# A change to a kernel

A Trainium2 kernel in Tile. Each change is traced through the code before it is run; then its result is given, and at the end why.

## The inputs

From the reference program:

~~~python
D_MODEL = 1024
BATCH = 1
SEQ = 256
DEPTH = 2
N_MIXERS = 4
HEAD_DIM = 64
N_HEADS_GROUP = D_MODEL // (N_MIXERS * HEAD_DIM)
GROUP_WIDTH = N_HEADS_GROUP * HEAD_DIM
MIX_WIDTH = N_MIXERS * GROUP_WIDTH
Q_BLK = 128
GRID_W = 64
NA_ROWS = 8
NA_COLS = 16
DIFF_QK_DIM = HEAD_DIM // 2
DIL_PATTERNS = ((128, 1), (512, 4), (2048, 16))
MLA_Q_RANK = D_MODEL // 4
MLA_KV_RANK = D_MODEL // 8
MLA_NOPE = HEAD_DIM
MLA_ROPE = HEAD_DIM // 2
MLA_V = HEAD_DIM
ROPE_THETA = 10000.0
T5_BUCKETS = 32
T5_MAX_DIST = 1024
T5_HEADS = 2 * N_HEADS_GROUP
D_FF = ((8 * D_MODEL + 3 * 256 - 1) // (3 * 256)) * 256
IN_WIDTH = 9 * GROUP_WIDTH + MLA_Q_RANK + MLA_KV_RANK + MLA_ROPE
EPS = 1e-6
SB_HEADS = D_MODEL // HEAD_DIM
SW_Q_HEADS = D_MODEL // HEAD_DIM
SW_KV_HEADS = max(1, SW_Q_HEADS // 8)
SW_GROUP = SW_Q_HEADS // SW_KV_HEADS
SW_IN = (SW_Q_HEADS + 2 * SW_KV_HEADS) * HEAD_DIM
WINDOW = 128
BLOCK = 128
ROPE_THETA_2 = 500000.0
ROT_DIM = HEAD_DIM // 4
N_MIXERS_2 = 2
def setup_inputs(seed=0):
    out = dict(first_inputs(seed))
    for name, value in second_inputs(seed + 1).items():
        if name != "x":
            out[name + "_2"] = value
    return out
def setup_inputs(seed=0):
    import zlib
    import numpy as np
    out = dict(_drawn_inputs(seed))
    spreads = {}
    factors = {'na_rpb': 3.742,
     'mla_q_norm': 8.0,
     'mla_kv_norm': 5.839,
     'norm_gains_2': 2.668,
     'sw_q_gain_2': 8.0,
     'sw_k_gain_2': 8.0,
     'sw_sinks_2': 125.171}
    for name, (base, spread) in spreads.items():
        noise = np.random.default_rng([zlib.crc32(name.encode()), seed]).standard_normal(out[name].shape)
        drawn = base * np.exp(spread * noise) if base else spread * noise
        out[name] = __import__('jax').numpy.asarray(drawn.astype(out[name].dtype))
    for name, factor in factors.items():
        out[name] = (out[name] * factor).astype(out[name].dtype)
    return out
~~~

## The kernel

This version passes the check below. Parts that the changes do not touch are left out, as marked.

~~~python
import math
from contextlib import ExitStack
import numpy as np
import concourse.bass as bass
import concourse.tile as tile
from concourse import mybir
from concourse._compat import with_exitstack
F32 = mybir.dt.float32
F32R = mybir.dt.float32r
BF16 = mybir.dt.bfloat16
I32 = mybir.dt.int32
AF = mybir.ActivationFunctionType
ALU = mybir.AluOpType
PSUM = bass.MemoryType.PSUM
D = 1024
S = 256
DEPTH = 2
NF = 22
DFF = NF * 128
EPS = 1e-6
NEG = -1e30
STAGES = 99
UNITS_PER_CHUNK = 2
def weight_units():
    units = []
    def add(key, name, idx, k0, nk, c0, nc):
        units.append((key, name, idx, k0, nk, c0, nc))
    def ffn(tag, gate, up, down):
        def dn(f):
            add((tag, "d", f), down[0], down[1], f, 1, 0, D)
# ... lines 31 to 42 left out
    def qkv(tag, name, idx, qc, kc, vc, parts="vqk"):
        for part in parts:
            if part == "v":
                for j in range(2):
                    add((tag, "v", j), name, idx, 4 * j, 4, vc, 256)
            else:
                c = qc if part == "q" else kc
                for j in range(2):
                    add((tag, part, j), name, idx, 0, 8, c + 128 * j, 128)
# ... lines 52 to 64 left out
    for i in range(DEPTH):
        n = "ffn_w_gate_up_2"
        ffn(("ffn2", i, 0), (n, (i, 0), 0), (n, (i, 0), DFF), ("ffn_w_down_2", (i, 0)))
        if i == 0:
            for g, parts in ((0, "v"), (1, "v"), (0, "qk"), (1, "qk"), (2, "vqk"), (3, "vqk")):
                qkv(("sb", g), "sb_w_in_2", (0,), 256 * g, D + 256 * g, 2 * D + 256 * g, parts)
            for k in range(8):
                add((("sbo",), k), "sb_w_out_2", (0,), k, 1, 0, D)
        else:
            for g in (4, 0, 1, 2, 3):
                for j in range(2):
# ... lines 76 to 78 left out
        ffn(("ffn2", i, 1), (n, (i, 1), 0), (n, (i, 1), DFF), ("ffn_w_down_2", (i, 1)))
    return units
C_ID = 0
C_NA = C_ID + 128
C_SW = C_NA + 64
C_NU = C_SW + 384
C_FL = C_NU + 128
C_RQ = C_FL + 128
C_RK = C_RQ + 64
C_IF = C_RK + 64
C_END = C_IF + 8
C_SB = C_END
C_LC = C_SB + 384
C_ALL = C_LC + 384
R_QG = 0
R_KG = 64
R_SI = 128
R_LA = 144
R_MQ = R_LA + 256
R_MK = R_MQ + 512
R_SU = R_MK + 256
R_END = R_SU + 128
def constants():
    c = np.zeros((128, C_ALL), np.float32)
    p = np.arange(128)
    c[:, C_ID:C_ID + 128] = np.eye(128)
    col = np.arange(64)
    lo = np.clip(col - 8, 0, 48)
    ok = (col[None, :] >= lo[:, None]) & (col[None, :] < lo[:, None] + 16)
    c[:, C_NA:C_NA + 64] = np.where(np.concatenate([ok, ok]), 0.0, NEG)
    k = np.arange(256)
    q1 = 128 + p
    ok = (k[None, :] <= q1[:, None]) & (q1[:, None] - k[None, :] < 128)
    c[:, C_SW:C_SW + 256] = np.where(ok, 0.0, NEG)
    c[:, C_SW + 256:C_SW + 384] = np.where(p[None, :] <= p[:, None], 0.0, NEG)
    c[:, C_NU:C_NU + 128] = np.where(p[:, None] >= p[None, :], -1.0, 0.0)
    c[:, C_FL:C_FL + 128] = np.eye(128)[::-1]
    f = (10000.0 ** (-np.arange(16) / 16)).astype(np.float32)
    for i in range(2):
        ang = ((128 * i + p).astype(np.float32)[:, None] * f[None, :]).astype(np.float64)
        for base, sc in ((C_RQ, 96.0 ** -0.5), (C_RK, 1.0)):
            c[:, base + 32 * i:base + 32 * i + 16] = np.cos(ang) * sc
            c[:, base + 32 * i + 16:base + 32 * i + 32] = np.sin(ang) * sc
    off = np.abs(np.arange(384)[None, :] - 128 - p[:, None])
    n = (off <= 64).astype(int) + (off % 4 == 0) + (off % 16 == 0)
    c[:, C_LC:C_LC + 384] = np.where(n > 0, np.log(np.maximum(n, 1)), NEG)
    m = np.where(p[:, None] >= p[None, :], NEG, 0.0)
    c[:, C_SB:C_SB + 128] = m
    c[:, C_SB + 256:C_SB + 384] = m
    c[:, C_IF:C_IF + 8] = (500000.0 ** (-np.arange(8) / 8)).astype(np.float32)
    return c
def t5_buckets():
    rel = np.arange(-255, 256)
    n = np.abs(rel)
    large = 8 + (np.log(np.maximum(n, 1) / 8) / math.log(128) * 8).astype(np.int64)
    return np.where(rel > 0, 16, 0) + np.where(n < 8, n, np.minimum(large, 15))
def two_pi_parts():
    parts, rest = [], 2 * math.pi
    for _ in range(4):
        m, e = math.frexp(rest)
        part = math.ldexp(math.floor(m * 256), e - 8)
        parts.append(part)
        rest -= part
    parts.append(float(np.float32(rest)))
    return parts
@with_exitstack
def kernel_body(ctx: ExitStack, tc: tile.TileContext, x_in, wst, gains, rows, pos, rpb, t5, cst_in, out):
    nc = tc.nc
    PE, ACT, DVE, POOL = nc.tensor, nc.scalar, nc.vector, nc.gpsimd
    pc = ctx.enter_context(tc.tile_pool(name="const", bufs=1))
    wk = ctx.enter_context(tc.tile_pool(name="work", bufs=2))
    pp = ctx.enter_context(tc.tile_pool(name="psum", bufs=4, space=PSUM))
    units = weight_units()
    chunks = []
    at = 0
    slot = []
    for c0 in range(0, len(units), UNITS_PER_CHUNK):
        group = units[c0:c0 + UNITS_PER_CHUNK]
        o = 0
        for u in group:
            slot.append((len(chunks), o, u[4] * u[6]))
            o += u[4] * u[6]
        chunks.append((at, o))
        at += 128 * o
    index = {u[0]: n for n, u in enumerate(units)}
    raw = {}
    split = {}
    done = {"load": 0, "split": 0}
    held = [False]
    RAW_BUFS, W_BUFS, LIVE = 3, 7, 6
    def load_chunk(c):
        off, n = chunks[c]
        t = wk.tile([128, n], F32, name="raw", tag="raw", bufs=RAW_BUFS)
        nc.sync.dma_start(out=t, in_=wst[off:off + 128 * n].rearrange("(p n) -> p n", p=128))
        raw[c] = t
    def split_piece(n, engine):
        ch, o, w = slot[n]
        while done["load"] <= min(ch + RAW_BUFS - 1, len(chunks) - 1):
            load_chunk(done["load"])
            done["load"] += 1
        hi = wk.tile([128, w], F32R, name="wh", tag="wh", bufs=W_BUFS)
        lo = wk.tile([128, w], F32R, name="wl", tag="wl", bufs=W_BUFS)
        src = raw[ch][:, o:o + w]
        ACT.activation(out=hi, in_=src, func=AF.Copy)
        engine.tensor_tensor(out=lo, in0=src, in1=hi.bitcast(F32), op=ALU.subtract)
        split[n] = (hi, lo)
        if n + 1 == len(slot) or slot[n + 1][0] != ch:
            del raw[ch]
    def ahead(n, engine=None):
        while done["split"] <= min(n, len(units) - 1):
            split_piece(done["split"], engine or DVE)
            done["split"] += 1
    def unit(key):
        n = index[key]
        ahead(n)
        return split[n]
    def pump(live=None, engine=None):
        while not held[0] and len(split) < (live or LIVE) and done["split"] < len(units):
            ahead(done["split"], engine)
    def free(key):
        del split[index[key]]
        pump()
    cst = pc.tile([128, C_END], F32, name="cst")
    row = pc.tile([128, R_END], F32, name="row")
    x = pc.tile([128, 2, D], F32, name="x")
    hh = pc.tile([128, 2, 8, 128], F32R, name="hh")
    hl = pc.tile([128, 2, 8, 128], F32R, name="hl")
    ident = cst[:, C_ID:C_ID + 128]
    flip = cst[:, C_FL:C_FL + 128]
    mhalf = pc.tile([128, 8], F32, name="mhalf")
    maskb = pc.tile([128, 384], BF16, name="maskb")
    identb = pc.tile([128, 128], BF16, name="identb")
    bias_d = pc.tile([128, 4, 384], F32, name="bias_d")
    bias_c = pc.tile([128, 4, 384], F32, name="bias_c")
    lam = pc.tile([128, 2], F32, name="lam")
    rope = pc.tile([128, 2, 2, 8], F32, name="rope")
    def small(w, name):
        return wk.tile([128, w], F32, name=name, tag=name, bufs=3)
    def gbank(name):
        return pp.tile([128, 512], F32, name=name, tag="g", bufs=4)
    def dbank(name):
        return pp.tile([128, 512], F32, name=name, tag="d", bufs=4)
    def bc(ap, shape):
        return ap.to_broadcast(shape)
    def rsqrt_guess(v, w, div):
        h, y = small(8, "rh")[:, :w], small(8, "ry")[:, :w]
        POOL.tensor_tensor(out=y, in0=v, in1=mhalf[:, :w], op=ALU.pow)
        DVE.tensor_scalar(out=h, in0=v, scalar1=-0.5, scalar2=None, op0=ALU.mult)
        return y, h, div
    def rsqrt_step(y, h, div, w):
        t, z = small(8, "rt")[:, :w], small(8, "rz")[:, :w]
        f = div ** 0.5
        if w == 1:
            DVE.scalar_tensor_tensor(out=t, in0=y, scalar=h, in1=y, op0=ALU.mult, op1=ALU.mult)
        else:
            DVE.tensor_tensor(out=t, in0=y, in1=y, op=ALU.mult)
            DVE.tensor_tensor(out=t, in0=t, in1=h, op=ALU.mult)
        DVE.tensor_scalar(out=t, in0=t, scalar1=f, scalar2=1.5 * f, op0=ALU.mult, op1=ALU.add)
        DVE.tensor_tensor(out=z, in0=t, in1=y, op=ALU.mult)
        return z
    def rsqrt(v, w, div):
        return rsqrt_step(*rsqrt_guess(v, w, div), w)
    gain_t = {}
    gain_n = [0]
    def gains_to(n):
        while gain_n[0] <= min(n, 10):
            t = wk.tile([128, D], F32, name="gb", tag="gb", bufs=2)
            POOL.dma_start(out=t, in_=gains[gain_n[0]:gain_n[0] + 1, :].broadcast_to([128, D]))
            gain_t[gain_n[0]] = t
            gain_n[0] += 1
    def x_rstd(i):
        ss = small(2, "ss")
        for j in range(2):
            jk = wk.tile([128, 512], F32, name="junk", tag="t", bufs=3)
            ACT.activation(out=jk, in_=x[:, i, j * 512:(j + 1) * 512], func=AF.Square, accum_out=ss[:, j:j + 1])
        v = small(1, "sv")
        DVE.tensor_scalar(out=v, in0=ss[:, 0:1], scalar1=ss[:, 1:2], scalar2=EPS * D, op0=ALU.add, op1=ALU.add)
        return rsqrt(v, 1, D)
    xns = {}
    def norm_pre(n, i):
        r = x_rstd(i)
        for j in range(2):
            xn = wk.tile([128, 512], F32, name="xn", tag="p", bufs=3)
            sl = slice(j * 512, (j + 1) * 512)
            DVE.scalar_tensor_tensor(out=xn, in0=x[:, i, sl], scalar=r, in1=gain_t[n][:, sl], op0=ALU.mult, op1=ALU.mult)
            xns[i, j] = xn
        if i == 1:
            del gain_t[n]
            gains_to(n + 2)
    def norm_post(i):
        for j in range(2):
            xn = xns.pop((i, j))
            ps = gbank("tp")
            for k in range(4):
                PE.transpose(ps[:, k * 128:(k + 1) * 128], xn[:, k * 128:(k + 1) * 128], ident)
            hilo(ps, hh[:, i, 4 * j:4 * j + 4, :].rearrange("p k t -> p (k t)"),
                 hl[:, i, 4 * j:4 * j + 4, :].rearrange("p k t -> p (k t)"))
# ... lines 276 to 290 left out
    def residual(i, j, ps, scale=None):
        sl = slice(j * 512, (j + 1) * 512)
        if scale is None:
            DVE.tensor_tensor(out=x[:, i, sl], in0=ps, in1=x[:, i, sl], op=ALU.add)
        else:
            DVE.scalar_tensor_tensor(out=x[:, i, sl], in0=ps, scalar=scale, in1=x[:, i, sl], op0=ALU.mult, op1=ALU.add)
    def mm3(ps, lh, ll, rh, rl, first, last):
        PE.matmul(ps, lhsT=lh, rhs=rh, start=first, stop=False)
        PE.matmul(ps, lhsT=ll, rhs=rh, start=False, stop=False)
        PE.matmul(ps, lhsT=lh, rhs=rl, start=False, stop=last)
    def gemm_a(key, ps):
        wh, wl = unit(key)
        for k in range(8):
            sl = slice(k * 128, (k + 1) * 128)
            mm3(ps, wh[:, sl], wl[:, sl], hh[:, :, k, :], hl[:, :, k, :], k == 0, k == 7)
            if k == 3:
                yield
        free(key)
        yield
    def gemm_b(keys, outs, n, nk, tiles=(0, 1)):
        for i in tiles:
            for u, key in enumerate(keys):
                wh, wl = unit(key)
                for kk in range(nk):
                    k = u * nk + kk
                    sl = slice(kk * n, (kk + 1) * n)
                    mm3(outs[i], hh[:, i, k, :], hl[:, i, k, :], wh[:, sl], wl[:, sl], k == 0, k == 7)
                if i == 1:
                    free(key)
                yield
    def rows_product(key, ah, al, banks, i, first=False, last=False, halves=(0, 1)):
        wh, wl = unit(key)
        tk = slice(i * 128, (i + 1) * 128)
        for j in halves:
            sl = slice(j * 512, (j + 1) * 512)
            mm3(banks[i][j], ah[:, tk], al[:, tk], wh[:, sl], wl[:, sl], first, last)
        if i == 1 and 1 in halves:
            free(key)
    SKEW = 5
# ... lines 330 to 332 left out
        def ready(c):
            while acts(c) is None:
                yield "wait"
# ... lines 336 to 346 left out
        held[0] = True
# ... lines 348 to 351 left out
        held[0] = False
        pump(W_BUFS, POOL)
        held[0] = True
# ... lines 355 to 367 left out
        held[0] = False
        pump()
    def hilo(src, hi, lo):
        ACT.activation(out=hi, in_=src, func=AF.Copy)
        DVE.tensor_tensor(out=lo, in0=src, in1=hi.bitcast(F32), op=ALU.subtract)
    def act_tiles():
        return (wk.tile([128, 256], F32R, name="ah", tag="ah", bufs=8),
                wk.tile([128, 256], F32R, name="al", tag="al", bufs=8))
    def drain(gen):
        for _ in gen:
            pass
    def ffn(tag, scale, nxt):
# ... lines 380 to 390 left out
        for i in range(2):
            sg = wk.tile([128, 256], F32, name="sg", tag="sg", bufs=2)
# ... lines 393 to 397 left out
        def steps(n):
            for _ in range(n):
                next(down, None)
        for f in range(2, NF):
# ... lines 402 to 416 left out
            sg = wk.tile([128, 256], F32, name="sg", tag="sg", bufs=2)
# ... lines 418 to 425 left out
    def pipeline(tasks, fill, rate, lag=1):
        n = len(tasks)
        fill.rate = rate
        for t in range(n + 2 * lag):
            if t < n:
                tasks[t][0]()
            fill()
            if 0 <= t - 2 * lag < n:
                tasks[t - 2 * lag][2]()
            fill()
            if 0 <= t - lag < n:
                tasks[t - lag][1]()
            fill()
    class Filler:
        def __init__(self, gen):
            self.gen = gen
            self.seen = set()
            self.credit = 0.0
            self.rate = 1.0
        def step(self):
            v = next(self.gen, "end")
            if v == "end":
                return None
            if v is not None:
                self.seen.add(v)
            return v != "wait"
        def __call__(self, n=None):
            self.credit = min(self.credit + (self.rate if n is None else n), 3.0)
            while self.credit >= 1.0:
                self.credit -= 1.0
                if not self.step():
                    break
        def until(self, mark):
            while mark not in self.seen:
                assert self.step() is not None, mark
    def softmax_rows(ps, widths, t, mn, p, sm, bias, start=None):
        for b, (sl, bb) in enumerate(zip(widths, bias)):
            DVE.tensor_tensor_reduce(out=t[:, sl], in0=ps[:, sl], in1=bb, scale=-1.0,
                                     scalar=1e30 if start is None else start,
                                     op0=ALU.add, op1=ALU.min, accum_out=mn[:, b:b + 1])
            ACT.activation(out=p[:, sl], in_=t[:, sl], func=AF.Exp, scale=-1.0, bias=mn[:, b:b + 1],
                           accum_out=sm[:, b:b + 1])
    HALVES = (slice(0, 256), slice(256, 512))
    def transposed_p(p, n):
        ps = gbank("pT")
        return ps
    na_t, hanks = {}, {}
    def load_hank(l):
        hanks[l] = []
        for h in range(4):
            t = wk.tile([128, 6, 64], F32, name="hank", tag="cat", bufs=4)
            for rl in range(2):
                POOL.dma_start(out=t[(1 - rl) * 64:(2 - rl) * 64],
                               in_=bass.AP(rpb.tensor, rpb.offset + ((l * 4 + h) * 15 + 5 - rl) * 127,
                                           [[1, 64], [127, 6], [1, 64]]))
            hanks[l].append(t)
    def na_bias(l):
        na_t[l] = []
        for h in range(4):
            t = wk.tile([128, 6, 64], F32, name="na", tag="na", bufs=4)
            ps = gbank("flip")
            PE.matmul(ps[:, 0:384], lhsT=flip, rhs=hanks[l][h].rearrange("p a b -> p (a b)"), start=True, stop=True)
            DVE.tensor_tensor(out=t, in0=ps[:, 0:384].rearrange("p (a b) -> p a b", a=6),
                              in1=cst[:, C_NA:C_NA + 64].unsqueeze(1).to_broadcast([128, 6, 64]), op=ALU.add)
            na_t[l].append(t)
    def first_attention(l, nxt):
        marks = {}
        vt, qt, kt = {}, {}, {}
        mix = {k: None for k in range(8)}
        na = na_t[l]
        def qkv_fill(m, scale):
            ps = dbank("v")
            yield from gemm_b([(("mix", l, m), "v", j) for j in range(2)], [ps[:, 0:256], ps[:, 256:512]], 256, 4)
            t = wk.tile([128, 2, 256], F32, name="v", tag="v", bufs=3)
            ACT.activation(out=t.rearrange("p a b -> p (a b)"), in_=ps, func=AF.Copy)
            vt[m] = t
            for part, store in (("q", qt), ("k", kt)):
                ps = dbank(part)
                for j in range(2):
                    yield from gemm_a((("mix", l, m), part, j), ps[:, j * 256:(j + 1) * 256])
                t = wk.tile([128, 2, 256], F32, name="qk", tag="qk", bufs=6)
                ACT.activation(out=t.rearrange("p a b -> p (a b)"), in_=ps, func=AF.Copy,
                               scale=scale if part == "q" else 1.0)
                store[m] = t
            yield ("qkv", m)
        def out_fill():
            while mix[2] is None:
                yield "wait"
            order = (6, 7, 2, 3, 0, 1, 4, 5)
            yield from rows_steps([(("wo", l), k) for k in order], lambda c: mix[order[c]], None, nxt)
            yield "out"
        def all_fill():
            yield from qkv_fill(1, 32.0 ** -0.5)
            yield from qkv_fill(0, 0.125)
            yield from qkv_fill(2, 0.125)
            yield from out_fill()
        fill = Filler(all_fill())
        lows = [(("low", l), j) for j in range(4)]
        cqh = wk.tile([128, 2, 3, 128], F32R, name="cqh", tag="cqh", bufs=1)
        cql = wk.tile([128, 2, 3, 128], F32R, name="cql", tag="cql", bufs=1)
        kcat, qcat, v3 = [], [], wk.tile([128, 2, 256], F32, name="v", tag="v", bufs=3)
        def low(i):
# ... lines 528 to 537 left out
            jk = wk.tile([128, 512], F32, name="junk", tag="t", bufs=3)
# ... lines 539 to 544 left out
            c = wk.tile([128, 384], F32, name="cqn", tag="p", bufs=3)
# ... lines 546 to 549 left out
            kc = wk.tile([128, 4, 96], F32, name="kcat", tag="cat", bufs=4)
            t = wk.tile([128, 2, 2, 16], F32, name="rt", tag="rt2", bufs=1)
# ... lines 552 to 555 left out
            def four(ap):
                return ap.unsqueeze(1).to_broadcast([128, 4, 16])
# ... lines 558 to 561 left out
        def low_t(i, c):
            ps = gbank("tp")
            for k in range(3):
                PE.transpose(ps[:, k * 128:(k + 1) * 128], c[:, k * 128:(k + 1) * 128], ident)
            hilo(ps[:, 0:384], cqh[:, i].rearrange("p k t -> p (k t)"), cql[:, i].rearrange("p k t -> p (k t)"))
        def up(i):
# ... lines 568 to 579 left out
            qc = wk.tile([128, 4, 96], F32, name="qcat", tag="cat", bufs=4)
            ACT.activation(out=qc[:, :, 0:64], in_=q3[:, :, 0:64], func=AF.Copy, scale=96.0 ** -0.5)
            t = wk.tile([128, 2, 4, 2, 16], F32, name="rtq", tag="rtq", bufs=1)
# ... lines 583 to 592 left out
        def cat_t(cat, store, hp):
            ps = gbank("tp")
            for h in range(2):
                for i in range(2):
                    o = (2 * h + i) * 128
                    PE.transpose(ps[0:96, o:o + 128], cat[i][:, 2 * hp + h, :], ident)
            t = wk.tile([128, 2, 256], F32, name="qk", tag="qk", bufs=6)
            ACT.activation(out=t[0:96].rearrange("p a b -> p (a b)"), in_=ps[0:96, :], func=AF.Copy)
            store[3, hp] = t
# ... lines 602 to 621 left out
        def scores(m, h, c=None):
            ps = gbank("s")
            for i in range(2):
                if m == 3:
                    q, k, pr = qt[3, h // 2][:, h % 2], kt[3, h // 2][:, h % 2], slice(0, 96)
                elif c is None:
                    q, k, pr = qt[m][:, h // 2], kt[m][:, h // 2], slice((h % 2) * 64, (h % 2) * 64 + 64)
                else:
                    o = (h % 2) * 64 + 32 * c
                    q, k, pr = qt[m][:, h // 2], kt[m][:, h // 2], slice(o, o + 32)
                PE.matmul(ps[:, i * 256:(i + 1) * 256], lhsT=q[pr, i * 128:(i + 1) * 128], rhs=k[pr, :], start=True, stop=True)
            p = wk.tile([128, 512], F32, name="p", tag="p", bufs=3)
            mn, sm, rc = small(2, "mn"), small(2, "sm"), small(2, "rc")
            if m == 3:
                DVE.tensor_reduce(out=mn, in_=ps.rearrange("p (a b) -> p a b", a=2), axis=mybir.AxisListType.X, op=ALU.max)
                DVE.tensor_scalar(out=mn, in0=mn, scalar1=-1.0, scalar2=None, op0=ALU.mult)
                for i in range(2):
                    ACT.activation(out=p[:, HALVES[i]], in_=ps[:, HALVES[i]], func=AF.Exp, bias=mn[:, i:i + 1],
                                   accum_out=sm[:, i:i + 1])
            else:
                t = wk.tile([128, 512], F32, name="t", tag="t", bufs=3)
                if m == 0:
                    ps4 = ps.rearrange("p (i a b) -> p i a b", i=2, a=4)
                    bias = [na[h][:, 2 - 2 * i:6 - 2 * i].rearrange("p a b -> p (a b)") for i in range(2)]
                else:
                    bt = bias_d if m == 1 else bias_c
                    bias = [bt[:, h, 128 - 128 * i:384 - 128 * i] for i in range(2)]
                softmax_rows(ps, HALVES, t, mn, p, sm, bias)
            DVE.reciprocal(out=rc, in_=sm)
            return p, rc
        def transposes(p, name):
            ps = gbank(name)
            for kk in range(2):
                for i in range(2):
                    o = (kk * 2 + i) * 128
                    PE.transpose(ps[:, o:o + 128], p[:, i * 256 + kk * 128:i * 256 + kk * 128 + 128], ident)
            pt = wk.tile([128, 512], F32, name="pt", tag="pt", bufs=2)
            ACT.activation(out=pt, in_=ps, func=AF.Copy)
            return pt
        def plain_head(m, h):
            base = {3: 6, 0: 0, 2: 4}[m]
            def s1():
                if m != 3:
                    fill.until(("qkv", m))
                p, rc = scores(m, h)
                for i in range(2):
                    DVE.tensor_scalar(out=p[:, HALVES[i]], in0=p[:, HALVES[i]], scalar1=rc[:, i:i + 1], scalar2=None, op0=ALU.mult)
                state[m, h] = p
            def s2():
                state[m, h] = transposes(state[m, h], "pT")
# ... lines 672 to 685 left out
        def diff_head(h):
            def s1():
                fill.until(("qkv", 1))
                p0, r0 = scores(1, h, 0)
                for i in range(2):
                    DVE.tensor_scalar(out=p0[:, HALVES[i]], in0=p0[:, HALVES[i]], scalar1=r0[:, i:i + 1], scalar2=None, op0=ALU.mult)
                fill()
                p1, r1 = scores(1, h, 1)
                DVE.tensor_scalar(out=r1, in0=r1, scalar1=lam[:, l:l + 1], scalar2=-1.0, op0=ALU.mult, op1=ALU.mult)
                for i in range(2):
                    DVE.scalar_tensor_tensor(out=p0[:, HALVES[i]], in0=p1[:, HALVES[i]], scalar=r1[:, i:i + 1],
                                             in1=p0[:, HALVES[i]], op0=ALU.mult, op1=ALU.add)
                state[1, h] = p0
            def s2():
                state[1, h] = transposes(state[1, h], "pT")
            def s3():
# ... lines 702 to 710 left out
                if h == 3:
                    sq = wk.tile([128, 512], F32, name="sq", tag="t", bufs=3)
# ... lines 713 to 717 left out
                    on = wk.tile([128, 512], F32, name="on", tag="p", bufs=3)
# ... lines 719 to 725 left out
        def diff_out():
            on = state.pop((1, "on"))
            ps = gbank("oT")
            for j in range(2):
                for i in range(2):
                    PE.transpose(ps[:, (j * 2 + i) * 128:(j * 2 + i + 1) * 128], on[:, i * 256 + j * 128:i * 256 + j * 128 + 128], ident)
            for j in range(2):
                a = act_tiles()
                hilo(ps[:, j * 256:(j + 1) * 256], *a)
                mix[2 + j] = a
        def nothing():
            pass
# ... lines 738 to 741 left out
        def s3b():
            s3()
            diff_out()
# ... lines 745 to 748 left out
    def stick(nxt):
# ... lines 750 to 752 left out
        def values(groups):
            ps = {g: dbank("v") for g in groups}
            for i in range(2):
                for g in groups:
                    yield from gemm_b([(("sb", g), "v", j) for j in range(2)], {i: ps[g][:, 256 * i:256 * i + 256]}, 256, 4, (i,))
                yield f"tile{i}"
            for g in groups:
                t = wk.tile([128, 2, 256], F32, name="v", tag="v", bufs=3)
                ACT.activation(out=t.rearrange("p a b -> p (a b)"), in_=ps[g], func=AF.Copy)
                vt[g] = t
        def group(g):
            if g not in vt:
                yield from values((g,))
            for part, store in (("q", qt), ("k", kt)):
                ps = dbank(part)
                for j in range(2):
                    yield from gemm_a((("sb", g), part, j), ps[:, j * 256:(j + 1) * 256])
                t = wk.tile([128, 2, 256], F32, name="qk", tag="qk", bufs=6)
                ACT.activation(out=t.rearrange("p a b -> p (a b)"), in_=ps, func=AF.Copy,
                               scale=0.125 if part == "q" else 1.0)
                store[g] = t
            yield ("qkv", g)
        def out_fill():
            yield from rows_steps([(("sbo",), k) for k in range(8)], lambda c: mix[c], None, nxt)
            yield "out"
        def all_fill():
            yield from values((0, 1))
            for g in range(4):
                yield from group(g)
            yield from out_fill()
# ... lines 783 to 787 left out
        def head(n):
            g, h = divmod(n, 4)
            o = (h % 2) * 64
            pr = slice(o, o + 64)
            def s1():
                fill.until(("qkv", g))
                q, k = qt[g][:, h // 2], kt[g][:, h // 2]
                ps = gbank("z")
                PE.matmul(ps[:, 0:384], lhsT=identb, rhs=maskb, start=True, stop=False)
                PE.matmul(ps[:, 0:256], lhsT=k[pr, 0:128], rhs=q[pr, :], start=False, stop=False)
                PE.matmul(ps[:, 256:384], lhsT=k[pr, 128:256], rhs=q[pr, 128:256], start=False, stop=True)
                a = wk.tile([128, 384], F32, name="az", tag="t", bufs=3)
                ACT.activation(out=a, in_=ps[:, 0:384], func=AF.Abs)
                ACT.activation(out=a, in_=a, func=AF.Exp, scale=-1.0)
                ACT.activation(out=a, in_=a, func=AF.Ln, bias=1.0)
                sp = wk.tile([128, 384], F32, name="sp", tag="p", bufs=3)
                DVE.scalar_tensor_tensor(out=sp, in0=ps[:, 0:384], scalar=0.0, in1=a, op0=ALU.max, op1=ALU.add)
                state[n] = (ps, sp)
            def s2():
                ps, sp = state[n]
                nu, no = cst[:, C_NU:C_NU + 128], cst[:, C_NU:C_NU + 1].to_broadcast([128, 128])
                PE.matmul(ps[:, 0:256], lhsT=nu, rhs=sp[:, 0:256], start=False, stop=False, skip_group_check=True)
                PE.matmul(ps[:, 128:256], lhsT=no, rhs=sp[:, 256:384], start=False, stop=False, skip_group_check=True)
                PE.matmul(ps[:, 256:384], lhsT=nu, rhs=sp[:, 256:384], start=False, stop=True, skip_group_check=True)
                w = wk.tile([128, 384], F32, name="w", tag="pt", bufs=2)
                ACT.activation(out=w, in_=ps[:, 0:384], func=AF.Exp)
                state[n] = w
            def s3():
                w = state.pop(n)
                if h % 2 == 0:
                    state["o"] = gbank("o")
                ps = state["o"]
                PE.matmul(ps[pr, 0:256], lhsT=vt[g][:, 0, h * 64:(h + 1) * 64], rhs=w[:, 0:256], start=True, stop=False)
                PE.matmul(ps[pr, 128:256], lhsT=vt[g][:, 1, h * 64:(h + 1) * 64], rhs=w[:, 256:384], start=False, stop=True)
                if h % 2 == 1:
                    a = act_tiles()
                    hilo(ps[:, 0:256], *a)
                    mix[n // 2] = a
            return s1, s2, s3
        pipeline([head(n) for n in range(16)], fill, 0.87)
        fill.until("out")
    def window(nxt):
# ... lines 830 to 833 left out
        def squares(ps, heads):
            n = 2 * heads
            sq = wk.tile([128, 2, heads, 64], F32, name="sq", tag="t", bufs=3)
            ACT.activation(out=sq, in_=ps, func=AF.Square)
            ss = small(8, "ss8")[:, 0:n]
            DVE.tensor_reduce(out=ss, in_=sq.rearrange("p i h d -> p (i h) d"), axis=mybir.AxisListType.X, op=ALU.add)
            DVE.tensor_scalar(out=ss, in0=ss, scalar1=EPS * 64, scalar2=None, op0=ALU.add)
            return rsqrt_guess(ss, n, 64)
        def normed(ps, heads, gcol, guess):
            n = 2 * heads
            r = rsqrt_step(*guess, n)
            y = wk.tile([128, 2, heads, 64], F32, name="qn", tag="p", bufs=3)
# ... lines 846 to 849 left out
            for i in range(2):
                y16 = y[:, i, :, 0:16].rearrange("p h (a b) -> p h a b", a=2)
                t = wk.tile([128, 2, heads, 2, 8], F32, name="rts", tag="rtq", bufs=1)
# ... lines 853 to 857 left out
        def transposed(y):
            ps = gbank("tp")
            for j in range(2):
                for i in range(2):
                    PE.transpose(ps[:, (j * 2 + i) * 128:(j * 2 + i + 1) * 128],
                                 y[:, i, 2 * j:2 * j + 2, :].rearrange("p h d -> p (h d)"), ident)
            t = wk.tile([128, 2, 256], F32, name="qk", tag="qk", bufs=6)
            ACT.activation(out=t.rearrange("p a b -> p (a b)"), in_=ps, func=AF.Copy)
            return t
        def kv_done(ps, guess):
            ps3 = ps.rearrange("p (i c) -> p i c", i=2)
            y = normed(ps3[:, :, 0:128].rearrange("p i (h d) -> p i h d", h=2), 2, R_KG, guess)
            k4 = wk.tile([128, 2, 4, 64], F32, name="k4", tag="p", bufs=3)
            POOL.tensor_copy(out=k4.rearrange("p i (h c) d -> p (i h) c d", c=2),
                             in_=y.rearrange("p i h d -> p (i h) d").unsqueeze(2).to_broadcast([128, 4, 2, 64]))
            kT.append(k4)
        def in_fill():
            pend = None
            for g in (4, 0, 1, 2, 3):
# ... lines 877 to 888 left out
                if g == 4:
                    v = wk.tile([128, 2, 128], F32, name="v", tag="v", bufs=3)
# ... lines 891 to 897 left out
                    def pend(g=g, ps4=ps4, guess=guess):
                        qn[g] = normed(ps4, 4, R_QG, guess)
# ... lines 900 to 903 left out
        def all_fill():
            yield from in_fill()
            yield
            yield from rows_steps([(("swo",), k) for k in range(8)], lambda c: mix[c], None, nxt)
            yield "out"
        def q_ready(g):
            if g < 4 and g not in qT:
                fill.until(("q", g))
                qT[g] = transposed(qn.pop(g))
# ... lines 913 to 920 left out
        WID = (slice(0, 256), slice(256, 384))
        def head(n):
            g, h = divmod(n, 4)
            o = (h % 2) * 64
            pr = slice(o, o + 64)
            kv = n // 8
            def s1():
                q_ready(g)
                q, k = qT[g][:, h // 2], kT[0][:, kv]
                ps = gbank("s")
                PE.matmul(ps[:, 0:256], lhsT=q[pr, 128:256], rhs=k[pr, :], start=True, stop=True)
                PE.matmul(ps[:, 256:384], lhsT=q[pr, 0:128], rhs=k[pr, 0:128], start=True, stop=True)
                t = wk.tile([128, 384], F32, name="t", tag="t", bufs=3)
                p = wk.tile([128, 384], F32, name="p", tag="p", bufs=3)
                mn, sm, rc, es = small(2, "mn"), small(2, "sm"), small(2, "rc"), small(2, "es")
                softmax_rows(ps, WID, t, mn, p, sm, [cst[:, C_SW:C_SW + 256], cst[:, C_SW + 256:C_SW + 384]],
                             start=nsink[:, n:n + 1])
                ACT.activation(out=es, in_=mn, func=AF.Exp, bias=row[:, R_SI + n:R_SI + n + 1])
                DVE.tensor_tensor(out=sm, in0=sm, in1=es, op=ALU.add)
                DVE.reciprocal(out=rc, in_=sm)
                for b in range(2):
                    DVE.tensor_scalar(out=p[:, WID[b]], in0=p[:, WID[b]], scalar1=rc[:, b:b + 1], scalar2=None, op0=ALU.mult)
                state[n] = p
                if h == 3:
                    q_ready(g + 1)
            def s2():
                p = state[n]
                ps = gbank("pT")
                for c, src in enumerate((256, 0, 128)):
                    PE.transpose(ps[:, c * 128:(c + 1) * 128], p[:, src:src + 128], ident)
                pt = wk.tile([128, 384], F32, name="pt", tag="pt", bufs=2)
                ACT.activation(out=pt, in_=ps[:, 0:384], func=AF.Copy)
                state[n] = pt
            def s3():
                pt = state.pop(n)
                if h % 2 == 0:
                    state["o"] = gbank("o")
                ps = state["o"]
                v = vv[0]
                PE.matmul(ps[pr, 0:256], lhsT=v[:, 0, kv * 64:kv * 64 + 64], rhs=pt[:, 0:256], start=True, stop=False)
                PE.matmul(ps[pr, 128:256], lhsT=v[:, 1, kv * 64:kv * 64 + 64], rhs=pt[:, 256:384], start=False, stop=True)
                if h % 2 == 1:
                    a = act_tiles()
                    hilo(ps[:, 0:256], *a)
                    mix[n // 2] = a
            return s1, s2, s3
        pipeline([head(n) for n in range(16)], fill, 0.4, 2)
        fill.until("out")
    nsink = pc.tile([128, 16], F32, name="nsink")
    def toeplitz(dst, h0, add):
        for h in range(4):
            t = wk.tile([128, 384], F32, name="hank", tag="t", bufs=3)
            POOL.dma_start(out=t, in_=bass.AP(t5.tensor, t5.offset + (h0 + h) * 511, [[1, 128], [1, 384]]))
            ps = gbank("flip")
            PE.matmul(ps[:, 0:384], lhsT=flip, rhs=t, start=True, stop=True)
            if add is None:
                ACT.activation(out=dst[:, h], in_=ps[:, 0:384], func=AF.Copy)
            else:
                DVE.tensor_tensor(out=dst[:, h], in0=ps[:, 0:384], in1=add, op=ALU.add)
    def prepare():
        DVE.memset(mhalf, -0.5)
        nc.sync.dma_start(out=x[:, 0], in_=x_in[0, 0:128, :])
        ACT.dma_start(out=x[:, 1], in_=x_in[0, 128:256, :])
        gains_to(1)
        ACT.dma_start(out=cst, in_=cst_in[:, 0:C_END])
        POOL.dma_start(out=row, in_=rows.broadcast_to([128, R_END]))
        load_hank(0)
        ahead(3)
        norm_pre(0, 0)
        norm_post(0)
        norm_pre(0, 1)
        na_bias(0)
    def prepare_more():
        pi = pc.tile([128, 2], I32, name="pi")
        POOL.dma_start(out=pi, in_=pos)
        extra = []
        for c in (C_LC, C_SB):
            t = wk.tile([128, 384], F32, name="extra", tag="p", bufs=3)
            POOL.dma_start(out=t, in_=cst_in[:, c:c + 384])
            extra.append(t)
        toeplitz(bias_d, 0, None)
        toeplitz(bias_c, 4, extra[0])
        DVE.tensor_copy(out=maskb, in_=extra[1])
        DVE.tensor_copy(out=identb, in_=ident)
        DVE.tensor_scalar(out=nsink, in0=row[:, R_SI:R_SI + 16], scalar1=-1.0, scalar2=None, op0=ALU.mult)
        DVE.tensor_scalar(out=row[:, R_QG:R_QG + 64], in0=row[:, R_QG:R_QG + 64], scalar1=0.125, scalar2=None, op0=ALU.mult)
        for l in range(DEPTH):
            li = 0.8 - 0.6 * math.exp(-0.3 * l)
            v = row[:, R_LA + 128 * l:R_LA + 128 * (l + 1)].rearrange("p (a b d) -> p a b d", a=2, b=2)
            pr = pc.tile([128, 2, 32], F32, name=f"lp{l}")
            DVE.tensor_tensor(out=pr, in0=v[:, :, 0, :], in1=v[:, :, 1, :], op=ALU.mult)
            s2 = pc.tile([128, 2], F32, name=f"ls{l}")
            DVE.tensor_reduce(out=s2, in_=pr, axis=mybir.AxisListType.X, op=ALU.add)
            ACT.activation(out=s2, in_=s2, func=AF.Exp)
            DVE.tensor_tensor(out=lam[:, l:l + 1], in0=s2[:, 0:1], in1=s2[:, 1:2], op=ALU.subtract)
            DVE.tensor_scalar(out=lam[:, l:l + 1], in0=lam[:, l:l + 1], scalar1=li, scalar2=None, op0=ALU.add)
            sl = slice(R_SU + 64 * l, R_SU + 64 * (l + 1))
            DVE.tensor_scalar(out=row[:, sl], in0=row[:, sl], scalar1=1.0 - li, scalar2=None, op0=ALU.mult)
        pf = pc.tile([128, 2], F32, name="pf")
        DVE.tensor_copy(out=pf, in_=pi)
        ang = pc.tile([128, 2, 8], F32, name="ang")
        m = pc.tile([128, 2, 8], F32, name="angm")
        for i in range(2):
            DVE.tensor_scalar(out=ang[:, i], in0=cst[:, C_IF:C_IF + 8], scalar1=pf[:, i:i + 1], scalar2=None, op0=ALU.mult)
        magic = 1.5 * 2.0 ** 23
        for j, shift in ((0, 0.25), (1, 0.0)):
            DVE.tensor_scalar(out=m, in0=ang, scalar1=1.0 / (2 * math.pi), scalar2=shift, op0=ALU.mult, op1=ALU.add)
            DVE.tensor_scalar(out=m, in0=m, scalar1=magic, scalar2=None, op0=ALU.add)
            DVE.tensor_scalar(out=m, in0=m, scalar1=-magic, scalar2=-shift, op0=ALU.add, op1=ALU.add)
            a = pc.tile([128, 2, 8], F32, name=f"red{j}")
            for n, part in enumerate(two_pi_parts()):
                DVE.scalar_tensor_tensor(out=a, in0=m, scalar=-part, in1=ang if n == 0 else a, op0=ALU.mult, op1=ALU.add)
            pi32 = float(np.nextafter(np.float32(math.pi), np.float32(0)))
            DVE.tensor_scalar(out=a, in0=a, scalar1=pi32, scalar2=-pi32, op0=ALU.min, op1=ALU.max)
            ACT.activation(out=rope[:, :, j], in_=a, func=AF.Sin)
    with tc.manual_schedule():
# ... lines 1037 to 1045 left out
        stages.append((window, (), 10))
        stages.append((ffn, (("ffn2", 1, 1), 0.5), None))
        for n, (f, args, nxt) in enumerate(stages[:STAGES]):
            f(*args, nxt if n + 1 < min(STAGES, len(stages)) else None)
def layout(inputs):
    a = {k: np.asarray(v) for k, v in inputs.items()}
    parts = []
    us = weight_units()
    for c0 in range(0, len(us), UNITS_PER_CHUNK):
        cols = []
        for _, name, idx, k0, nk, c, n in us[c0:c0 + UNITS_PER_CHUNK]:
            w = a[name][idx][k0 * 128:(k0 + nk) * 128, c:c + n]
            cols.append(w.reshape(nk, 128, n).transpose(1, 0, 2).reshape(128, nk * n))
        parts.append(np.concatenate(cols, axis=1).reshape(-1))
    gains = np.concatenate([
        a["attn_norm"][0:1], a["ffn_norm"][0:1], a["attn_norm"][1:2], a["ffn_norm"][1:2],
        a["final_norm"].reshape(1, D), a["norm_gains_2"].reshape(6, D)])
    rows = np.concatenate([a[k].reshape(-1) for k in (
        "sw_q_gain_2", "sw_k_gain_2", "sw_sinks_2", "diff_lambda", "mla_q_norm", "mla_kv_norm", "diff_subln")])
    return {
        "x": a["x"],
        "w": np.concatenate(parts),
        "gains": gains,
        "rows": rows.reshape(1, R_END),
        "pos": np.ascontiguousarray(a["positions_2"].reshape(2, 128).T),
        "rpb": np.pad(a["na_rpb"], ((0, 0), (0, 0), (0, 0), (48, 48))),
        "t5": np.ascontiguousarray(a["t5_table"][t5_buckets()].T),
        "cst": constants(),
    }
_OUTS = [((1, S, D), "float32")]
def kernel(**inputs):
    import concourse.bacc as _bacc
    import concourse.tile as _tile
# ... lines 1079 to 1082 left out
    for name, v in layout(inputs).items():
        arrays[f"in_{name}_dram"] = v
        args.append(nc.dram_tensor(f"in_{name}_dram", v.shape, _mybir.dt.from_np(v.dtype), kind="ExternalInput").ap())
    for i, (shape, dtype) in enumerate(_OUTS):
        dt = _mybir.dt.from_np(np.dtype(dtype))
        args.append(nc.dram_tensor(f"out_{i}_dram", shape, dt, kind="ExternalOutput").ap())
    with _tile.TileContext(nc) as tc:
        kernel_body(tc, *args)
    r = _run(nc, [arrays], core_ids=[0])
    return r.results[0]["out_0_dram"]
~~~

## The check

Each version is built for the chip and then run in the instruction-level simulator with its race detector on. The run must end, and the outputs must be finite and agree with the reference within bounds. A version can fail by a data race, a semaphore race, a deadlock, NaN or inf, wrong values, a read of memory that it has not written, or a refusal by the build. The simulator fills memory that was never written with NaN and refuses most reads of bytes that still belong to an earlier tile. Tile gives a tile its slot at its first write; tiles of one tag take their slots in the order in which the code first writes them, while other ready work may be reordered; a deadlock over slots is found when the kernel is built.

## Change 1, to the kernel above

~~~diff
--- before.py
+++ after.py
@@ -82,8 +82,7 @@
 C_NA = C_ID + 128
 C_SW = C_NA + 64
 C_NU = C_SW + 384
-C_FL = C_NU + 128
-C_RQ = C_FL + 128
+C_RQ = C_NU + 128
 C_RK = C_RQ + 64
 C_IF = C_RK + 64
 C_END = C_IF + 8
@@ -112,7 +111,6 @@
     c[:, C_SW:C_SW + 256] = np.where(ok, 0.0, NEG)
     c[:, C_SW + 256:C_SW + 384] = np.where(p[None, :] <= p[:, None], 0.0, NEG)
     c[:, C_NU:C_NU + 128] = np.where(p[:, None] >= p[None, :], -1.0, 0.0)
-    c[:, C_FL:C_FL + 128] = np.eye(128)[::-1]
     f = (10000.0 ** (-np.arange(16) / 16)).astype(np.float32)
     for i in range(2):
         ang = ((128 * i + p).astype(np.float32)[:, None] * f[None, :]).astype(np.float64)
@@ -171,11 +169,13 @@
         t = wk.tile([128, n], F32, name="raw", tag="raw", bufs=RAW_BUFS)
         nc.sync.dma_start(out=t, in_=wst[off:off + 128 * n].rearrange("(p n) -> p n", p=128))
         raw[c] = t
+    def loads_to(c):
+        while done["load"] <= min(c, len(chunks) - 1):
+            load_chunk(done["load"])
+            done["load"] += 1
     def split_piece(n, engine):
         ch, o, w = slot[n]
-        while done["load"] <= min(ch + RAW_BUFS - 1, len(chunks) - 1):
-            load_chunk(done["load"])
-            done["load"] += 1
+        loads_to(ch + RAW_BUFS - 1)
         hi = wk.tile([128, w], F32R, name="wh", tag="wh", bufs=W_BUFS)
         lo = wk.tile([128, w], F32R, name="wl", tag="wl", bufs=W_BUFS)
         src = raw[ch][:, o:o + w]
@@ -204,7 +204,7 @@
     hh = pc.tile([128, 2, 8, 128], F32R, name="hh")
     hl = pc.tile([128, 2, 8, 128], F32R, name="hl")
     ident = cst[:, C_ID:C_ID + 128]
-    flip = cst[:, C_FL:C_FL + 128]
+    zero = pc.tile([128, 1], F32, name="zero")
     mhalf = pc.tile([128, 8], F32, name="mhalf")
     maskb = pc.tile([128, 384], BF16, name="maskb")
     identb = pc.tile([128, 128], BF16, name="identb")
@@ -243,7 +243,7 @@
     def gains_to(n):
         while gain_n[0] <= min(n, 10):
             t = wk.tile([128, D], F32, name="gb", tag="gb", bufs=2)
-            POOL.dma_start(out=t, in_=gains[gain_n[0]:gain_n[0] + 1, :].broadcast_to([128, D]))
+            nc.sync.dma_start(out=t, in_=gains[gain_n[0]:gain_n[0] + 1, :].broadcast_to([128, D]))
             gain_t[gain_n[0]] = t
             gain_n[0] += 1
     def x_rstd(i):
@@ -475,24 +475,21 @@
         for h in range(4):
             t = wk.tile([128, 6, 64], F32, name="hank", tag="cat", bufs=4)
             for rl in range(2):
-                POOL.dma_start(out=t[(1 - rl) * 64:(2 - rl) * 64],
-                               in_=bass.AP(rpb.tensor, rpb.offset + ((l * 4 + h) * 15 + 5 - rl) * 127,
-                                           [[1, 64], [127, 6], [1, 64]]))
+                nc.sync.dma_start(out=t[rl * 64:(rl + 1) * 64],
+                                  in_=bass.AP(rpb.tensor, rpb.offset + ((l * 4 + h) * 15 + 5 - rl) * 127,
+                                              [[1, 64], [127, 6], [1, 64]]))
             hanks[l].append(t)
     def na_bias(l):
         na_t[l] = []
         for h in range(4):
             t = wk.tile([128, 6, 64], F32, name="na", tag="na", bufs=4)
-            ps = gbank("flip")
-            PE.matmul(ps[:, 0:384], lhsT=flip, rhs=hanks[l][h].rearrange("p a b -> p (a b)"), start=True, stop=True)
-            DVE.tensor_tensor(out=t, in0=ps[:, 0:384].rearrange("p (a b) -> p a b", a=6),
+            DVE.tensor_tensor(out=t, in0=hanks[l][h][:, :, ::-1],
                               in1=cst[:, C_NA:C_NA + 64].unsqueeze(1).to_broadcast([128, 6, 64]), op=ALU.add)
             na_t[l].append(t)
     def first_attention(l, nxt):
         marks = {}
         vt, qt, kt = {}, {}, {}
         mix = {k: None for k in range(8)}
-        na = na_t[l]
         def qkv_fill(m, scale):
             ps = dbank("v")
             yield from gemm_b([(("mix", l, m), "v", j) for j in range(2)], [ps[:, 0:256], ps[:, 256:512]], 256, 4)
@@ -642,7 +639,7 @@
                 t = wk.tile([128, 512], F32, name="t", tag="t", bufs=3)
                 if m == 0:
                     ps4 = ps.rearrange("p (i a b) -> p i a b", i=2, a=4)
-                    bias = [na[h][:, 2 - 2 * i:6 - 2 * i].rearrange("p a b -> p (a b)") for i in range(2)]
+                    bias = [na_t[l][h][:, 2 - 2 * i:6 - 2 * i].rearrange("p a b -> p (a b)") for i in range(2)]
                 else:
                     bt = bias_d if m == 1 else bias_c
                     bias = [bt[:, h, 128 - 128 * i:384 - 128 * i] for i in range(2)]
@@ -967,39 +964,43 @@
         pipeline([head(n) for n in range(16)], fill, 0.4, 2)
         fill.until("out")
     nsink = pc.tile([128, 16], F32, name="nsink")
-    def toeplitz(dst, h0, add):
-        for h in range(4):
-            t = wk.tile([128, 384], F32, name="hank", tag="t", bufs=3)
-            POOL.dma_start(out=t, in_=bass.AP(t5.tensor, t5.offset + (h0 + h) * 511, [[1, 128], [1, 384]]))
-            ps = gbank("flip")
-            PE.matmul(ps[:, 0:384], lhsT=flip, rhs=t, start=True, stop=True)
-            if add is None:
-                ACT.activation(out=dst[:, h], in_=ps[:, 0:384], func=AF.Copy)
-            else:
-                DVE.tensor_tensor(out=dst[:, h], in0=ps[:, 0:384], in1=add, op=ALU.add)
+    def load_t5():
+        tiles = []
+        for h in range(8):
+            t = wk.tile([128, 384], F32, name="hank", tag="qk", bufs=6)
+            nc.sync.dma_start(out=t, in_=bass.AP(t5.tensor, t5.offset + h * 511, [[1, 128], [1, 384]]))
+            tiles.append(t)
+        return tiles
     def prepare():
         DVE.memset(mhalf, -0.5)
+        DVE.memset(zero, 0.0)
         nc.sync.dma_start(out=x[:, 0], in_=x_in[0, 0:128, :])
-        ACT.dma_start(out=x[:, 1], in_=x_in[0, 128:256, :])
-        gains_to(1)
-        ACT.dma_start(out=cst, in_=cst_in[:, 0:C_END])
-        POOL.dma_start(out=row, in_=rows.broadcast_to([128, R_END]))
-        load_hank(0)
-        ahead(3)
+        gains_to(0)
+        nc.sync.dma_start(out=cst, in_=cst_in[:, 0:C_END])
+        loads_to(0)
+        nc.sync.dma_start(out=x[:, 1], in_=x_in[0, 128:256, :])
+        loads_to(2)
         norm_pre(0, 0)
+        ahead(1)
         norm_post(0)
         norm_pre(0, 1)
+        ahead(5)
+        nc.sync.dma_start(out=row, in_=rows.broadcast_to([128, R_END]))
+        load_hank(0)
+    def prepare_more():
         na_bias(0)
-    def prepare_more():
+        tiles = load_t5()
         pi = pc.tile([128, 2], I32, name="pi")
-        POOL.dma_start(out=pi, in_=pos)
+        nc.sync.dma_start(out=pi, in_=pos)
         extra = []
         for c in (C_LC, C_SB):
-            t = wk.tile([128, 384], F32, name="extra", tag="p", bufs=3)
-            POOL.dma_start(out=t, in_=cst_in[:, c:c + 384])
+            t = wk.tile([128, 384], F32, name="extra", tag="t", bufs=3)
+            nc.sync.dma_start(out=t, in_=cst_in[:, c:c + 384])
             extra.append(t)
-        toeplitz(bias_d, 0, None)
-        toeplitz(bias_c, 4, extra[0])
+        for h in range(4):
+            DVE.tensor_tensor(out=bias_d[:, h], in0=tiles[h][:, ::-1], in1=zero.to_broadcast([128, 384]), op=ALU.add)
+        for h in range(4):
+            DVE.tensor_tensor(out=bias_c[:, h], in0=tiles[4 + h][:, ::-1], in1=extra[0], op=ALU.add)
         DVE.tensor_copy(out=maskb, in_=extra[1])
         DVE.tensor_copy(out=identb, in_=ident)
         DVE.tensor_scalar(out=nsink, in0=row[:, R_SI:R_SI + 16], scalar1=-1.0, scalar2=None, op0=ALU.mult)
@@ -1068,8 +1069,8 @@
         "gains": gains,
         "rows": rows.reshape(1, R_END),
         "pos": np.ascontiguousarray(a["positions_2"].reshape(2, 128).T),
-        "rpb": np.pad(a["na_rpb"], ((0, 0), (0, 0), (0, 0), (48, 48))),
-        "t5": np.ascontiguousarray(a["t5_table"][t5_buckets()].T),
+        "rpb": np.ascontiguousarray(np.pad(a["na_rpb"], ((0, 0), (0, 0), (0, 0), (48, 48)))[..., ::-1]),
+        "t5": np.ascontiguousarray(a["t5_table"][t5_buckets()[::-1]].T),
         "cst": constants(),
     }
 _OUTS = [((1, S, D), "float32")]
~~~

### Trace

1. The hunks in order.
- Constants: `C_FL` is removed, so `C_RQ`, `C_RK`, `C_IF`, `C_END`, `C_SB`, `C_LC` and `C_ALL` move down by 128; the host fill of `C_FL` goes.
- `loads_to(c)` is split out of `split_piece`.
- `flip` goes; `zero` [128,1] is added to pool `const`.
- `gains_to` moves from the POOL queue to sync.
- `load_hank` moves to sync and swaps its two partition halves. `na_bias` drops PE and PSUM tag "g" and reads the tile backwards along its last dimension.
- `na = na_t[l]` goes; `scores` reads `na_t[l][h]`.
- `toeplitz` is replaced by `load_t5`: 8 tiles, tag "qk" (6 slots), on sync.
- `prepare` is reordered. `na_bias(0)` moves to `prepare_more`, `extra` moves from tag "p" to "t", and the biases become DVE adds.
- Host: `rpb` and `t5` are stored reversed.

2. Constants. `C_RQ` = `C_NU + 128` = 704, after 0 (ident), 128 (NA), 192 (SW) and 576 (NU). `C_RK` = 768, `C_IF` = 832, `C_END` = 840, `C_SB` = 840, `C_LC` = 1224, `C_ALL` = 1608. Every host write uses the names. `cst_in[:, 0:C_END]` fills exactly the tile `cst`. The readers of `flip` in print were `na_bias` and `toeplitz`, and both are rewritten. Closed.

3. Are the neighbourhood bias values the same?
- Old load: the half for `rl` sat at `(1 - rl) * 64`, with tile[q,a,b] = pad[5-rl+a][q+b]. The flip sends output row m to tile row 127-m. For m = 64·rl + c the source is row 63-c of half `1 - rl`, giving pad[5-rl+a][63-c+b].
- New load: the padded row is 127 wide (the code's stride of 127), so rev[x] = pad[126-x]. The tile at 64·rl + c holds rev[c+b'] = pad[126-c-b'].
- Reading with `::-1` puts b' = 63-b, which gives pad[63-c+b]. Equal.
- Ends: c=0, b=0 gives 63 and c=63, b=63 gives 63. c=0, b=63 gives 126, the row's last element. No index leaves the row, and the copy is contiguous by `np.ascontiguousarray`.

4. The relative bias.
- Old: out[m,j] = t5[127-m+j].
- New: rev[x] = t5[510-x], tile[p,j'] = t5[510-p-j'], j' = 383-j, which gives t5[127-p+j]. Equal.
- The largest load index is 127+383 = 510, inside the 511 stride. The buckets are reversed on the axis of length 511 before `.T`, which is the axis meant.
- Head offsets 0 to 3 go to `bias_d` and 4 to 7 to `bias_c`, as with `h0` 0 and 4. The first adds `zero`, written by `DVE.memset(zero, 0.0)` in `prepare`; the second adds `extra[0]`, the `C_LC` block.

5. Are the new operands legal? `tiles[h][:, ::-1]` starts at element 383 and steps -1 on a free dimension; dim 0 still steps one row. All operands are SBUF fp32 tensors starting at partition 0, so the two-input quadrant hazard for VectorE does not arise. For reverse steps, the Trainium skill gives a unit step of +1 or -1 as a condition of VectorE's 2x mode, so a backwards pattern is a normal one. Output and input are different tiles, so no in-place overlap arises. `zero.to_broadcast([128, 384])` is a step-0 input.

6. DMA on sync. None of the moved loads casts: `pos` goes to an I32 tile and the rest are fp32. The Trainium skill reserves casts and accumulation for GpSimd's queue; plain copies may go through sync. Each hank half needs 64·6 = 384 runs, far below 65,535 per engine. Source broadcasts repeat only the source. Tile semaphores, not queue order, order the readers.

7. Sync order in `prepare`, first trips.
- x0, gain 0, `cst`, chunk 0, x1, chunks 1 and 2 fill fresh slots: 3 "raw" and 1 of 2 "gb".
- `norm_pre(0, 0)` reads x0, gain 0 and `mhalf`, all written before.
- `ahead(1)` splits units 0 and 1 of chunk 0; `loads_to(2)` adds nothing. `norm_post(0)` needs `ident`, written by the `cst` load.
- `norm_pre(0, 1)` calls `gains_to(2)`: gain 1 takes the second slot. Gain 2 waits for gain 0's readers, which were issued just above and depend on x1, already ahead on sync.
- `ahead(5)`: unit 2 is in chunk 1, so chunk 3 loads after the splits of 0 and 1. Unit 4 is in chunk 2, so chunk 4 loads after 2 and 3. Six pairs of W slots are used, under 7.
- `row` and the four hanks follow. Every wait on this queue points to earlier work, so no cycle appears.

8. Can later trips of `gains_to` close a loop? Gain n+2 reuses gain n's slot, and its readers precede `gains_to(n + 2)` in `norm_pre`. The last trip stops at index 10. Later weight loads sit behind it on sync, but the norm needs only weights requested earlier. Delay is possible; a cycle is not shown.

9. Eight "qk" tiles through six slots. With six free, tiles 0 to 5 load. Tile 6 waits for tile 0's reader `bias_d[:, 0]` and tile 7 for `bias_d[:, 1]`. These adds need only `zero`, so both proceed; then `pi` and `extra` load, and `bias_c` runs. With k free slots, tile 7 waits for the reader of tile 7-k. For k of 3 or less that is a `bias_c` add needing `extra[0]`, queued behind tile 7 on sync: a cycle. Does k fall that low? It depends on how many "qk" tiles live where `prepare_more` is called, and that call is in left-out lines. Open, conditional.

10. Tag "cat" has 4 slots. `load_hank(0)` takes all four, and the readers are now in `na_bias(0)`, first in `prepare_more`. `kcat` in `low` is the next writer of the tag. If `prepare_more` runs before `low`, the slots free in time. If it ran after, `kcat` would wait on a later DVE add, a likely deadlock. The call line is left out. Dropping `na = na_t[l]` allows `na_bias(0)` to come after entry to `first_attention`, which keeps this question alive but does not settle it. For layer 1, `load_hank(1)` and `na_bias(1)` are also called in left-out lines.

11. Tag "t" has three slots: `extra` takes two. Their readers, the `bias_c` adds and `tensor_copy(out=maskb...)`, come within `prepare_more`, with no other "t" write between. Earlier "t" tiles in print are `junk`, written and not read later, so they release. `row` is loaded before the in-place scaling in `prepare_more`, and the rescaled columns are the same.

12. Removed PE work: `gbank("flip")` allocations disappear, so tag "g" only gets freer. `scores` reads `na_t[l][h]` when called, and m=0 needs `na_bias(l)` to have been traced by then; `bias_d` for m=1 already required `prepare_more` before its scores. The space growth is one tiny `zero` tile against a smaller `cst`.

13. Weighing. Both reversals are exact, and the printed queues order only on earlier work. The riskiest new access is the reuse of slots by `load_t5` ahead of the `extra` loads; with six free slots it closes at `in0=tiles[h][:, ::-1], in1=zero...`, which needs no later DMA. The remaining doubt is a slot deadlock over "cat" or "qk", should the unseen call of `prepare_more` come late. The printed lines show no failure, so a pass is forecast, with deadlock as the alternative.

Verdict before the run: it passes the check (chance of passing: 62 in 100).

### Result

The version deadlocked.

~~~text
DeadlockException: Deadlock detected!
Tile kcat_240 (needed by I-244, InstTensorTensor from kernel.py::555) is waiting for a slot of tag 'cat' of pool 'work' (bufs=4); all of that tag's slots are held by hank_180, hank_183, hank_186, hank_189.
Tile raw_449 (needed by I-450, InstDMACopy from kernel.py::170) is waiting for a slot of tag 'raw' (without tag= or offset=, a tile's tag is its name) of pool 'work' (bufs=3); all of that tag's slots are held by raw_292, raw_314, raw_374.
If the tiles on a line above must be live at the same time, raise bufs= for their tag or give some of them another tag.
  line 1090, in kernel: with _tile.TileContext(nc) as tc:
~~~

## Trying a fix

Step 10 found it: `kcat_240` needs a "cat" slot, but `hank_180` to `hank_189` keep all four because `na_bias(0)` moved into `prepare_more`; `raw_449` follows from that. It returns to `prepare`. Step 9's "qk" doubt is the same slip, so `load_t5` gets loads paired with readers.

~~~diff
--- before.py
+++ after.py
@@ -965,11 +965,8 @@
         fill.until("out")
     nsink = pc.tile([128, 16], F32, name="nsink")
-    def load_t5():
-        tiles = []
-        for h in range(8):
-            t = wk.tile([128, 384], F32, name="hank", tag="qk", bufs=6)
-            nc.sync.dma_start(out=t, in_=bass.AP(t5.tensor, t5.offset + h * 511, [[1, 128], [1, 384]]))
-            tiles.append(t)
-        return tiles
+    def load_t5(h):
+        t = wk.tile([128, 384], F32, name="hank", tag="t", bufs=3)
+        nc.sync.dma_start(out=t, in_=bass.AP(t5.tensor, t5.offset + h * 511, [[1, 128], [1, 384]]))
+        return t
     def prepare():
         DVE.memset(mhalf, -0.5)
@@ -988,18 +985,17 @@
         nc.sync.dma_start(out=row, in_=rows.broadcast_to([128, R_END]))
         load_hank(0)
+        na_bias(0)
     def prepare_more():
-        na_bias(0)
-        tiles = load_t5()
         pi = pc.tile([128, 2], I32, name="pi")
         nc.sync.dma_start(out=pi, in_=pos)
         extra = []
         for c in (C_LC, C_SB):
-            t = wk.tile([128, 384], F32, name="extra", tag="t", bufs=3)
+            t = wk.tile([128, 384], F32, name="extra", tag="p", bufs=3)
             nc.sync.dma_start(out=t, in_=cst_in[:, c:c + 384])
             extra.append(t)
         for h in range(4):
-            DVE.tensor_tensor(out=bias_d[:, h], in0=tiles[h][:, ::-1], in1=zero.to_broadcast([128, 384]), op=ALU.add)
+            DVE.tensor_tensor(out=bias_d[:, h], in0=load_t5(h)[:, ::-1], in1=zero.to_broadcast([128, 384]), op=ALU.add)
         for h in range(4):
-            DVE.tensor_tensor(out=bias_c[:, h], in0=tiles[4 + h][:, ::-1], in1=extra[0], op=ALU.add)
+            DVE.tensor_tensor(out=bias_c[:, h], in0=load_t5(4 + h)[:, ::-1], in1=extra[0], op=ALU.add)
         DVE.tensor_copy(out=maskb, in_=extra[1])
         DVE.tensor_copy(out=identb, in_=ident)
~~~

The four "cat" tiles are now read in `prepare`, before `kcat`. Each t5 load waits only for adds traced earlier, and `extra[0]` is requested before the loads that need it. The tags "t" and "p" serve the same tiles as in the passing kernel, so the unseen call of `prepare_more` should find room. What remains is the first real run of the backwards reads and of the sync order, which the deadlock hid. Both look sound, so a pass is likely. Chance of passing: 86 in 100.

The patched version passed the check.

The run confirms that the version builds and passes the check; it was not run on a chip. The patch cures the fault. It gives up the later `na_bias(0)` and the six "qk" slots for loading t5 tiles ahead of their adds; another tag for the hanks was open too. "The same slip" is false: the message names no "qk" tile, and that hunk, a guess at the unseen call, was never tested alone. "Waits only for adds" is too: `junk` also uses "t".

## Why change 1 failed

By the stated check a tag's first writes happen in code order, and the message shows slots still held by tiles whose readers have not run. So a tile's last reader must be able to run without waiting for the write that needs its slot. The call of `prepare_more` is not printed, but the slots named in the message show that it follows the write of `kcat`. Before the change, `na_bias(0)` closed `prepare`, so the hanks were read before any `kcat`.

On a chip. The build stops while the instructions are being ordered, so no program exists and nothing reaches a chip.

The trace in hindsight. Step 10 found the exact pair, "`kcat` would wait on a later DVE add, a likely deadlock", and then left it open. Step 13 kept it only as a remaining doubt and forecast a pass. The call order is not printed, so certainty was not available.

Printed code leaned the other way. The change itself replaced `na = na_t[l]` at the entry of `first_attention` by `na_t[l][h]` inside `scores`. That edit is needed only if `na_bias(0)` runs after `first_attention(0, ...)` has been entered, and `low` is defined there. Step 10 even noted the edit, but gave it too little weight.

Step 9's worry over eight "qk" tiles in `load_t5` was not what the build met. The patched version removes those tiles from "qk" together with the "cat" fault, so its pass does not show whether that worry was justified.

To carry over. When a change moves the last reader of a tile to a later function, list every other tile of that tag held at the load or first written between the load and the new reader; if the tiles still held fill all of `bufs`, the next one waits for ever where the last readers of all of them stand behind that write. A variable lookup made lazy in the same diff hints how late the reader now runs.
